# A change to a kernel

A Trainium2 kernel in raw Bass. Each change is traced through the code before it is run; then its result is given, and at the end why.

## The inputs

From the reference program:

~~~python
D_MODEL = 1024
BATCH = 1
SEQ = 512
DEPTH = 2
DN_HEADS = 8
DN_HEAD_DIM = 128
DN_WIDTH = DN_HEADS * DN_HEAD_DIM
DN_CONV = 4
DN_CHUNK = 64
SWA_Q_HEADS = 16
SWA_KV_HEADS = 2
SWA_HEAD_DIM = 64
SWA_GROUP = SWA_Q_HEADS // SWA_KV_HEADS
SWA_WIDTH = SWA_Q_HEADS * SWA_HEAD_DIM
SWA_KV_WIDTH = SWA_KV_HEADS * SWA_HEAD_DIM
WINDOW = 128
SWA_BLOCK = 128
ROPE_THETA = 500000.0
ROPE_DIM = SWA_HEAD_DIM // 4
D_FF = 2816
FFN_CONV = 3
EPS = 1e-6
IN_SIZES = (3 * DN_WIDTH, DN_WIDTH, DN_HEADS, DN_HEADS, SWA_WIDTH, SWA_KV_WIDTH, SWA_KV_WIDTH, D_MODEL, D_MODEL)
IN_TOTAL = 4 * DN_WIDTH + 2 * DN_HEADS + SWA_WIDTH + 2 * SWA_KV_WIDTH + 2 * D_MODEL
DEPTH_2 = 1
CHUNK = 64
LEFT_CHUNKS = 8
BAND_CHUNKS = LEFT_CHUNKS + 1
BAND = BAND_CHUNKS * CHUNK
N_HEADS = 8
HEAD_DIM = 64
ATTN_WIDTH = N_HEADS * HEAD_DIM
MAX_REL = 128
N_REL = CHUNK + MAX_REL
ATTN_SCALE = 1.0 / math.sqrt(HEAD_DIM)
NEG_INF = -1e30
SSM_WIDTH = 512
SSM_GROUP = 16
SSM_GROUPS = SSM_WIDTH // SSM_GROUP
def setup_inputs(seed=0):
    out = dict(first_inputs(seed))
    for name, value in second_inputs(seed + 1).items():
        if name != "x":
            out[name + "_2"] = value
    return out
def setup_inputs(seed=0):
    import zlib
    import numpy as np
    out = dict(_drawn_inputs(seed))
    spreads = {}
    factors = {'norm_mix': 4.42,
     'dn_norm': 6.836,
     'swa_q_norm': 8.0,
     'swa_k_norm': 8.0,
     'swa_sinks': 4.686,
     'norm_ffn': 2.903,
     'ffn_conv_b': 4.975,
     'norm_gain_2': 8.0,
     'rel_bias_2': 8.0,
     'ssm_a_re_2': 64.0,
     'ssm_a_im_2': 64.0,
     'ssm_log_dt_2': 64.0,
     'ssm_b_re_2': 64.0,
     'ssm_b_im_2': 64.0,
     'ssm_c_re_2': 64.0,
     'ssm_c_im_2': 64.0,
     'b_glu_2': 60.488,
     'gate_bias_2': 45.395,
     'final_gain_2': 7.925}
    for name, (base, spread) in spreads.items():
        noise = np.random.default_rng([zlib.crc32(name.encode()), seed]).standard_normal(out[name].shape)
        drawn = base * np.exp(spread * noise) if base else spread * noise
        out[name] = __import__('jax').numpy.asarray(drawn.astype(out[name].dtype))
    for name, factor in factors.items():
        out[name] = (out[name] * factor).astype(out[name].dtype)
    return out
~~~

## The kernel

This version passes the check below. Parts that the changes do not touch are left out, as marked.

~~~python
import math
from contextlib import ExitStack
import numpy as np
import concourse.bass as bass
from concourse import mybir
F32 = mybir.dt.float32
F32R = mybir.dt.float32r
I32 = mybir.dt.int32
ALU = mybir.AluOpType
ACT = mybir.ActivationFunctionType
AX_X = mybir.AxisListType.X
ds = bass.ds
P = 128
D, T, DEPTH = 1024, 512, 2
KD, TT = D // P, T // P
# ... lines 16 to 22 left out
GA_COL = SV_COL + 128
GB_COL = GA_COL + D
HD = 64
# ... lines 26 to 28 left out
MASKED = -1e30
AW = 512
NH2 = 8
N_REL = 192
NG, GC, NS = 32, 16, 64
ST = NG * NS // P
# ... lines 35 to 39 left out
LEVELS = (2, 4, 8, 16, 32, 64)
def constants():
    j, i = np.meshgrid(np.arange(P), np.arange(P), indexing="ij")
    parts = {
        "ident": (j == i),
        "ones": np.ones((P, P)),
        "block_ones": (j // HD == i // HD),
        "upto": (j <= i),
        "before": (j < i),
        "pair": (j % 2 == 0) & (i == j + 1),
    }
    for s in LEVELS:
        col = np.array([c for c in range(P) if (c // s) % 2 == 0])
        parts[f"level{s}"] = ((np.arange(P)[:, None] // s) == (col[None, :] // s + 1))
# ... lines 54 to 60 stand in the diff
    for o in range(P):
        if d[o] < half:
            swap[o + half, o] = -1
        elif d[o] < ROPE_DIM:
            swap[o - half, o] = 1
    parts["swap"] = swap
    inv = np.power(np.float32(ROPE_THETA), -np.arange(half, dtype=np.float32) / np.float32(half))
    parts["inv_freq"] = np.where(d < ROPE_DIM, inv[d % half], 0.0)[:, None]
    parts["half_pi"] = np.full((P, 1), math.pi / 2)
    parts["eps"] = np.full((P, 1), EPS)
    parity = (np.arange(P) // GC) % 2
    parts["parity"] = (parity[:, None] == (np.arange(P) // NS)[None, :])
    b_row = (np.arange(P) // NS)
    parts["b_parity"] = (b_row[:, None] == (np.arange(32) // GC)[None, :])
    parts["flip"] = (j + i == P - 1)
    parts["time"] = np.broadcast_to(np.arange(T), (P, T))
    at, n = {}, 0
    for name, a in parts.items():
        at[name] = (n, a.shape[1])
        n += a.shape[1]
    return np.ascontiguousarray(np.concatenate([a.astype(np.float32) for a in parts.values()], 1)), at
ADA, TM, SW, QKV, ADA_REST, Z, MERGE, WO, UP, DOWN, SLABS = 0, 8, 9, 14, 26, 42, 46, 62, 66, 88, 100
N_ADA, N_REST = TM - ADA, Z - ADA_REST
G_TM, G_SW, G_QKV, G_Z, G_MERGE, G_WO, G_UP, G_DOWN = 0, 2, 12, 36, 44, 76, 84, 128
RING = 2
BANKS = 4
# ... lines 87 to 89 left out
def build(nc, d, out):
    _, where = constants()
    n_const = where[SECOND][0]
    with ExitStack() as ctx:
# ... lines 94 to 96 left out
        def const(name):
            a, n = where[name]
            return cst[:, a:a + n]
        ident, ones = const("ident"), const("ones")
        x = sb("x", [P, KD, T])
        hh, hl = sb("hh", [P, KD, T], F32R), sb("hl", [P, KD, T], F32R)
        ring = sb("ring", [P, RING, 2048])
        kd = sb("kd", [P, 2, P + T])
        vs = sb("vs", [P, TT + 1, P])
        cos_t, sin_t = sb("cos_t", [P, T]), sb("sin_t", [P, T])
        pv = sb("pv", [P, 3 * P])
# ... lines 108 to 111 left out
        sink = sb("sink", [P, 16])
        at_arena = (nc.sbuf_base + 63) // 64 * 64
        split = nc.alloc_sbuf_tensor_at("split", [P, 60, T], F32R, offset=at_arena)
        big = nc.alloc_sbuf_tensor_at("big", [P, 32, T], F32, offset=at_arena)
        sq = nc.alloc_sbuf_tensor_at("sq", [P, KD, T], F32, offset=at_arena + 32 * 4 * T)
        wk = nc.alloc_sbuf_tensor_at("wk", [P, 20, T], F32, offset=at_arena + 40 * 4 * T)
        SPLIT_SQ, SPLIT_WK, SPLIT_W = 32, 40, 52
        ps = [ctx.enter_context(nc.psum_tensor(f"ps{b}", [P, T], F32)) for b in range(8)]
# ... lines 120 to 122 left out
        def over_heads(ap, n=4):
            return ap.unsqueeze(1).broadcast_to([P, n, ap.shape[1]])
# ... lines 125 to 130 left out
        def halves(pt, nk, w=P):
# ... lines 132 to 134 left out
        def products(landed, high_made, low_made, part_made, evacuated):
            def make_high(act, n, e, pt, nk=KD, i=0, step=0, per=0):
                if e == 0:
                    act.wait_ge(landed[n % RING], 16 * (n // RING + 1) + i * (16 * step // RING))
                if not isinstance(i, int) or pt + per * i >= 2:
                    act.wait_ge(part_made, pt - 1 + i * per)
                nc.scalar.activation(halves(pt, nk)[0], slot(n, nk)[:, :, e * P:(e + 1) * P], ACT.Copy).then_inc(high_made, 1)
            def make_low(eng, on, n, e, pt, nk=KD, i=0, per=0):
                eng.wait_ge(high_made, pt + 1 + i * per)
                on.tensor_tensor(halves(pt, nk)[1], slot(n, nk)[:, :, e * P:(e + 1) * P], halves(pt, nk)[0], ALU.subtract
                                 ).then_inc(low_made, 1)
            def run_ahead(make, first, count, pt0, work, nk, rounds, loop, started, ahead):
# ... lines 147 to 156 left out
                            make(ahead, t + 2 - count, pt0 + count * (rounds - 1) + t + 2, KD, 0, 0)
                        work(t, i)
                if not started:
                    one(0, 0)
                    one(1, 0)
                if rounds > 1:
                    with loop(0, rounds - 1) as i:
                        body(i, False)
                body(rounds - 1, True)
            def stage_high(act, first, count, pt0, work, nk=KD, rounds=1, started=False, ahead=None):
                def make(n, e, pt, k, i, per):
                    make_high(act, n, e, pt, k, i, per // 2, per)
                run_ahead(make, first, count, pt0, work, nk, rounds, act.Fori, started, ahead)
            def stage_low(eng, on, first, count, pt0, nk=KD, rounds=1, started=False, ahead=None):
# ... lines 171 to 187 stand in the diff
                return ins
            return make_high, make_low, stage_high, stage_low, gemm, by_token
        def merge_work(g0, part_made, evacuated, stage_high, first, nk, ahead):
            def on_act(act, m_sum, m_high, m_low, merged, bias):
                nc.scalar.sem_inc(m_low, 2)
                def work(t, i):
                    side, m, product = t // 4, t % 2, t // 2 % 2
                    if not product:
                        gt = g0 + t
                        act.wait_ge(part_made, gt + 1 + 8 * i)
                        act.wait_ge(m_low, 2 * i + m + 1)
                        nc.scalar.activation(wk[:, 8 + 2 * side + m, :], ps[gt % BANKS][:, :], ACT.Sigmoid,
                                             bias=bias(side, m, i)).then_inc(evacuated[gt % BANKS], 1)
# ... lines 201 to 205 left out
            def on_dve(dve, m_sum, m_high, m_low, merged):
                with dve.Fori(0, 4) as i:
                    for side in range(2):
                        for m in range(2):
                            gate, gt = g0 + 4 * side + m, g0 + 4 * side + 2 + m
                            a = wk[:, 8 + 2 * side + m, :]
                            dve.wait_ge(evacuated[gate % BANKS], gate // BANKS + 1 + 2 * i)
                            dve.wait_ge(part_made, gt + 1 + 8 * i)
                            nc.vector.tensor_tensor(a, a, ps[gt % BANKS][:, :], ALU.mult).then_inc(evacuated[gt % BANKS], 1)
                            if side:
                                dve.wait_ge(evacuated[gt % BANKS], gt // BANKS + 1 + 2 * i)
                                nc.vector.tensor_tensor(wk[:, 8 + m, :], wk[:, 8 + m, :], wk[:, 10 + m, :], ALU.add
                                                        ).then_inc(m_sum, 1)
                    for m in range(2):
                        dve.wait_ge(m_high, 2 * i + m + 1)
                        nc.vector.tensor_tensor(merged[1][:, ds(2 * i + m, 1), :], wk[:, 8 + m, :].unsqueeze(1),
                                                merged[0][:, ds(2 * i + m, 1), :], ALU.subtract).then_inc(m_low, 1)
            return on_act, on_dve
        def norm(sem, name, gains, shifts, whole=None):
            squared, summed, rs, scaled, high = (sem(name + s) for s in ("_squared", "_summed", "_rs", "_scaled", "_high"))
            dst = wk[:, 4:12, :] if whole is None else whole
            with nc.Block() as block:
                @block.tensor
                def _(pe):
                    for k in range(KD):
                        pe.wait_ge(squared, k + 1)
                        nc.tensor.matmul(ps[7][:, :], ones, wk[:, k % 2, :], start=(k == 0), stop=(k == KD - 1)
                                         ).then_inc(summed, 1)
                @block.scalar
                def _(act):
# ... lines 236 to 241 left out
                    nc.scalar.activation(wk[:, 2, :], ps[7][:, :], ACT.Ln, bias=eps, scale=1 / D).then_inc(rs, 1)
                    act.wait_ge(rs, 1)
                    nc.scalar.activation(wk[:, 3, :], wk[:, 2, :], ACT.Exp, scale=-0.5).then_inc(rs, 1)
                    if whole is None:
                        for k in range(KD):
                            act.wait_ge(scaled, k + 1)
                            nc.scalar.activation(hh[:, k, :], dst[:, k, :], ACT.Identity,
                                                 bias=0.0 if shifts is None else shifts[:, k:k + 1]).then_inc(high, 1)
                @block.vector
                def _(dve):
                    dve.wait_ge(rs, 2)
                    def low(k):
                        dve.wait_ge(high, k + 1)
# ... lines 255 to 267 left out
            def sem(name):
                s = st.enter_context(nc.semaphore(name))
                setup_sems.append(s.num)
                return s
# ... lines 272 to 281 left out
                def _(sp):
                    sp.dma_start(cst[:, 0:n_const], d["consts"][:, 0:n_const]).then_inc(cst_in, 16)
                    sp.dma_start(crow, d["c"].rearrange("a (k p) -> (a k) p", p=P)).then_inc(c_in, 16)
                    sp.dma_start(posi, d["positions"][0, :].partition_broadcast(P)).then_inc(pos_in, 16)
                    sp.dma_start(xt, d["x"][0].rearrange("(t p) c -> p t c", p=P)).then_inc(x_in, 16)
                @block.gpsimd
                def _(pool):
                    nc.gpsimd.memset(kd[:, :, 0:P], 0.0).then_inc(pads, 1)
                    nc.gpsimd.memset(vs[:, 0, :], 0.0).then_inc(pads, 1)
# ... lines 291 to 337 left out
        with ExitStack() as st:
            layer_sems = []
            def sem(name):
                s = st.enter_context(nc.semaphore(name))
                layer_sems.append(s.num)
                return s
# ... lines 344 to 346 left out
            high_made, low_made = sem("high_made"), sem("low_made")
            part_made = sem("part_made")
            evacuated = [sem(f"evacuated{b}") for b in range(BANKS)]
            make_high, make_low, stage_high, stage_low, gemm, by_token = products(
# ... lines 351 to 374 left out
            def load_slab(sp, l, n, i=0, step=0):
# ... lines 376 to 384 left out
                if n < TM or ADA_REST <= n < Z:
                    c0 = 256 * (n if n < TM else n - ADA_REST + N_ADA)
# ... lines 387 to 400 left out
                elif n < WO:
                    w, c0 = ((d["w_in"], GA_COL), (d["w_dn_out"], 0), (d["w_in"], GB_COL), (d["w_swa_out"], 0)
# ... lines 403 to 413 left out
            with nc.Fori(0, DEPTH) as l:
# ... lines 415 to 423 left out
                with nc.Block() as block:
                    @block.sync
                    def _(sp):
                        for n in range(RING):
                            load_slab(sp, l, n)
                        at = 0
# ... lines 430 to 474 left out
                    def _(act):
                        act.wait_ge(sink_in, 16)
                        act.wait_ge(gate_in, 32)
# ... lines 478 to 489 left out
                with nc.Block() as block:
                    @block.sync
                    def _(sp):
                        for n in range(TM + RING, QKV + RING):
                            load_slab(sp, l, n)
# ... lines 495 to 527 left out
                    def _(act):
# ... lines 529 to 545 left out
                        nc.scalar.activation(beta, ab[:, :, 8:16], ACT.Exp, scale=-1.0).then_inc(ab_act, 1)
                        act.wait_ge(ab_dve, 3)
                        nc.scalar.activation(tb, tb, ACT.Exp, scale=-1.0).then_inc(ab_act, 1)
                        act.wait_ge(ab_act, 3)
                        nc.scalar.activation(tb, tb, ACT.Ln, bias=1.0).then_inc(ab_act, 1)
# ... lines 551 to 559 left out
                        for j in range(NSW):
# ... lines 561 to 566 left out
                            act.wait_ge(part_made, G_SW + j + 1)
# ... lines 568 to 573 left out
                    def _(dve):
                        dve.wait_ge(tm_kept, 2)
                        nc.vector.tensor_tensor(ta, ab[:, :, 0:8], small[:, 8:16].unsqueeze(1).broadcast_to([P, TT, 8]),
                                                ALU.add).then_inc(ab_dve, 1)
# ... lines 578 to 582 left out
                        nc.vector.tensor_scalar(beta, beta, 1.0, None, ALU.add).then_inc(ab_dve, 1)
# ... lines 584 to 592 left out
                        def rope(j):
# ... lines 594 to 600 left out
                            nc.vector.tensor_tensor(dst, wk[:, 6 + j % 2, :], wk[:, 8, :], ALU.add).then_inc(w_rot, 1)
                        for j in range(NSW):
# ... lines 603 to 611 left out
                            nc.vector.sem_inc(evacuated[(G_SW + j) % BANKS], 1)
                            if j >= 1:
                                rope(j - 1)
                        rope(NSW - 1)
                    @block.gpsimd
                    def _(pool):
                        make_low(pool, nc.gpsimd, TM, 0, G_TM)
                        pool.wait_ge(high_made, G_TM + 2)
                        nc.gpsimd.tensor_tensor(ab_split[1], ab_raw, ab_split[0], ALU.subtract).then_inc(low_made, 1)
                        for j in range(2):
                            make_low(pool, nc.gpsimd, SW, j, G_SW + j)
                        for j in range(NSW):
                            if j + 2 < NSW:
                                make_low(pool, nc.gpsimd, SW + j // 2 + 1, j % 2, G_SW + j + 2)
                            pool.wait_ge(w_scaled, j + 1)
                            if j >= 2:
# ... lines 628 to 812 stand in the diff
                        @block.tensor
                        def _(pe):
                            nc.tensor.sem_inc(summed, 2)
                            with pe.Fori(0, tiles // 2) as i:
                                for e in range(2):
                                    pe.wait_ge(squared, 2 * i + e + 1)
                                    pe.wait_ge(scaled, 2 * i + e + 1)
                                    nc.tensor.matmul(ps[4 + e][:, :], ones, wk[:, e, :], start=True, stop=True
                                                     ).then_inc(summed, 1)
                        @block.scalar
                        def _(act):
                            exp_ln_tables()
                            nc.scalar.sem_inc(scaled, 2)
# ... lines 826 to 857 left out
                (d_p, d_pc, d_tp, d_t, d_tt, d_ttc, d_ks, d_r, d_vn, d_vnc, d_o, d_ds, d_state, d_ostored) = (
                    sem("d_" + s) for s in ("p", "pc", "tp", "t", "tt", "ttc", "ks", "r", "vn", "vnc", "o", "ds",
# ... lines 860 to 876 left out
                with nc.Block() as block:
# ... lines 878 to 885 left out
                    def _(pool):
                        with pool.Fori(0, TT) as i:
                            pool.wait_ge(d_state, 2 * i + 2)
                            pool.wait_ge(d_ostored, 2 * i + 2)
                            nc.gpsimd.tensor_copy(vc, big[:, 16:24, ds(i * P, P)]).then_inc(d_vcopied, 1)
                            for g in range(2):
                                at = 6 * i + 3 * g
                                pool.wait_ge(d_vprod, 8 * i + 4 * g + 4)
                                nc.gpsimd.tensor_tensor(L[g], L[g], over_heads(const("before")), ALU.mult).then_inc(d_pool, 1)
# ... lines 895 to 1095 left out
                with nc.Block() as block:
                    @block.sync
                    def _(sp):
                        for n in range(Z + RING, MERGE + RING):
                            load_slab(sp, l, n)
                    @block.gpsimd
                    def _(pool):
                        stage_low(pool, nc.gpsimd, Z, 8, G_Z, ahead=MERGE)
                    @block.tensor
                    def _(pe):
                        for t in range(8):
                            gemm(pe, G_Z + t, (hh, hl))
                    @block.scalar
                    def _(act):
                        def high(t):
                            act.wait_ge(z_mult, t + 1)
                            nc.scalar.activation(o_dn[0][:, t, :], wk[:, t, :], ACT.Copy).then_inc(z_high, 1)
# ... lines 1113 to 1148 left out
                    def _(pool):
                        stage_low(pool, nc.gpsimd, MERGE, 8, G_MERGE, rounds=4, started=True, ahead=WO)
# ... lines 1151 to 1157 left out
                    def _(act):
                        merge_act(act, m_sum, m_high, m_low, merged, lambda side, m, i: 0.0)
                    @block.vector
                    def _(dve):
                        merge_dve(dve, m_sum, m_high, m_low, merged)
                with nc.Block() as block:
                    @block.sync
                    def _(sp):
                        for n in range(WO + RING, UP + RING):
                            load_slab(sp, l, n)
                    @block.scalar
                    def _(act):
                        stage_high(act, WO, 8, G_WO, lambda t, i: None, started=True, ahead=UP)
                    @block.gpsimd
                    def _(pool):
                        stage_low(pool, nc.gpsimd, WO, 8, G_WO, started=True, ahead=UP)
                    @block.tensor
                    def _(pe):
                        for t in range(8):
                            gemm(pe, G_WO + t, merged)
# ... lines 1178 to 1190 left out
                with nc.Block() as block:
# ... lines 1192 to 1201 left out
                    def _(pool):
                        stage_low(pool, nc.gpsimd, UP, 8, G_UP, rounds=5, started=True, ahead=UP + 20)
                        stage_low(pool, nc.gpsimd, UP + 20, 4, G_UP + 40, started=True, ahead=DOWN)
# ... lines 1205 to 1212 left out
                    def _(dve):
                        nc.vector.sem_inc(u_mult, 4)
                        def conv(j, i=0):
                            gt = up_a(j)
                            y, bank = wk[:, 4 + j % 4, :], ps[gt % BANKS]
# ... lines 1218 to 1273 left out
                    def _(act):
                        stage_high(act, DOWN, 12, G_DOWN, lambda t, i: None, nk=DOWN_K, rounds=2, started=True)
                    @block.gpsimd
                    def _(pool):
                        stage_low(pool, nc.gpsimd, DOWN, 12, G_DOWN, nk=DOWN_K, rounds=2, started=True)
# ... lines 1279 to 1311 left out
            def sem(name):
                return st.enter_context(nc.semaphore("b_" + name))
# ... lines 1314 to 1432 left out
                    def step(ins):
                        steps[0] += 1
                        ins.then_inc(s_step, 1)
                        dve.wait_ge(s_step, steps[0])
# ... lines 1437 to 1497 left out
                def _(sp):
                    for n in range(RING, RING + 2):
                        load_slab_2(sp, n)
                @block.tensor
                def _(pe):
                    for t in range(4):
                        gemm(pe, T_U + t, (hh, hl))
                @block.gpsimd
                def _(pool):
                    stage_low(pool, nc.gpsimd, U2, 4, T_U)
                @block.scalar
                def _(act):
                    def keep(t, i):
                        act.wait_ge(part_made, T_U + t + 1)
                        nc.scalar.activation(u2[:, t, :], ps[t][:, :], ACT.Copy).then_inc(evacuated[t], 1)
                    stage_high(act, U2, 4, T_U, keep)
# ... lines 1514 to 1529 left out
                def _(sp):
                    for n in range(2 * RING, GLU2 + RING):
                        load_slab_2(sp, n)
# ... lines 1533 to 1768 left out
                def _(sp):
                    for n in range(GLU2 + RING, MERGE2 + RING):
                        load_slab_2(sp, n)
                @block.tensor
                def _(pe):
                    pe.wait_ge(g_gelu, 8)
                    for t in range(8):
                        gemm(pe, T_GLU + t, y_split, nk=4)
                @block.gpsimd
                def _(pool):
                    stage_low(pool, nc.gpsimd, GLU2, 8, T_GLU, nk=4, ahead=MERGE2)
# ... lines 1780 to 1831 left out
                def _(sp):
                    for n in range(MERGE2 + RING, WO2 + RING):
                        load_slab_2(sp, n)
                @block.tensor
                def _(pe):
                    with pe.Fori(0, 4) as i:
                        for n, rhs in enumerate(((hh, hl), attn, (hh, hl), ssm)):
                            for e in range(2):
                                gemm(pe, T_MERGE + 2 * n + e, rhs, nk=merge_k[n], i=i, per=8)
                @block.gpsimd
                def _(pool):
                    stage_low(pool, nc.gpsimd, MERGE2, 8, T_MERGE, nk=merge_k, rounds=4, started=True, ahead=WO2)
                @block.scalar
                def _(act):
                    merge_act(act, m_sum, m_high, m_low, merged,
                              lambda side, m, i: pv[:, ds(20 + 8 * side + m + 2 * i, 1)])
                @block.vector
                def _(dve):
                    merge_dve(dve, m_sum, m_high, m_low, merged)
            with nc.Block() as block:
                @block.sync
                def _(sp):
                    for n in range(WO2 + RING, SLABS2):
                        load_slab_2(sp, n)
                @block.tensor
                def _(pe):
                    for t in range(8):
                        gemm(pe, T_WO + t, merged)
                @block.scalar
                def _(act):
                    stage_high(act, WO2, 8, T_WO, lambda t, i: None, started=True)
                @block.gpsimd
                def _(pool):
                    stage_low(pool, nc.gpsimd, WO2, 8, T_WO, started=True)
# ... lines 1866 to 1874 left out
            def sem(name):
                return st.enter_context(nc.semaphore(name))
# ... lines 1877 to 1891 left out
                def _(act):
                    for n in range(2 * TT):
                        act.wait_ge(o_turned, n + 1)
                        nc.scalar.activation(rowsT[:, n // 2, (n % 2) * T:(n % 2 + 1) * T], ps[n % 4][:, :], ACT.Copy
                                             ).then_inc(o_copied, 1)
# ... lines 1897 to 1908 left out
    table, _ = constants()
# ... lines 1910 to 1918 left out
~~~

## The check

Each version is built for the chip and then run in the instruction-level simulator with its race detector on. The run must end, and the outputs must be finite and agree with the reference within bounds. A version can fail by a data race, a semaphore race, a deadlock, NaN or inf, wrong values, a read of memory that it has not written, or a refusal by the build. The simulator fills memory that was never written with NaN and refuses most reads of bytes that still belong to an earlier tile.

## Change 1, to the kernel above

~~~diff
--- before.py
+++ after.py
@@ -54,7 +54,6 @@
     q, k = np.meshgrid(np.arange(P), np.arange(2 * P), indexing="ij")
     rel = q + P - k
     parts["window"] = np.where((rel >= 0) & (rel < P), 0.0, MASKED)
-    parts["ahead"] = np.concatenate([np.full((P, P), MASKED)] + (TT - 1) * [parts["window"][:, :P]], 1)
     d = np.arange(P) % HD
     half = ROPE_DIM // 2
     swap = np.zeros((P, P))
@@ -171,17 +170,19 @@
                 def make(n, e, pt, k, i, per):
                     make_low(eng, on, n, e, pt, k, i, per)
                 run_ahead(make, first, count, pt0, lambda t, i: None, nk, rounds, eng.Fori, started, ahead)
-            def gemm(pe, gt, rhs, nk=KD, i=0, per=0, weights=None, m=P):
-                pe.wait_ge(low_made, gt + 1 + i * per)
-                if gt >= BANKS:
-                    pe.wait_ge(evacuated[gt % BANKS], gt // BANKS + i * (per // BANKS))
+            def gemm(pe, gt, rhs, nk=KD, i=0, per=0, weights=None, m=P, half=None):
+                if half != 1:
+                    pe.wait_ge(low_made, gt + 1 + i * per)
+                    if gt >= BANKS:
+                        pe.wait_ge(evacuated[gt % BANKS], gt // BANKS + i * (per // BANKS))
                 w_high, w_low = weights or halves(gt, nk)
-                for k in range(nk):
+                for k in range(nk) if half is None else range(half * nk // 2, (half + 1) * nk // 2):
                     for w, r in ((w_high, rhs[0]), (w_high, rhs[1]), (w_low, rhs[0])):
                         ins = nc.tensor.matmul(ps[gt % BANKS][0:m, :], w[:, k, :], r[:, k, :],
                                                start=(k == 0 and w is w_high and r is rhs[0]),
                                                stop=(k == nk - 1 and w is w_low))
-                ins.then_inc(part_made, 1)
+                if half != 0:
+                    ins.then_inc(part_made, 1)
             def by_token(bank, whole, n=P):
                 for t in range(TT):
                     ins = nc.tensor.transpose(bank[:, n * t:n * t + n], whole[:, t * P:(t + 1) * P], ident[0:n, 0:n])
@@ -628,185 +629,177 @@
                                 pool.wait_ge(w_rot, 2 * (j - 1))
                             nc.gpsimd.tensor_tensor(wk[:, 6 + j % 2, :], wk[:, 4 + j % 2, :], cos_t[:, :], ALU.mult
                                                     ).then_inc(w_cos, 1)
-                a_mid, a_mask = sem("a_mid"), sem("a_mask")
-                a_copied, a_scored, a_pre, a_exp, a_post, a_tp, a_tc, a_out, a_done = (
-                    sem("a_copied"), sem("a_scored"), sem("a_pre"), sem("a_exp"), sem("a_post"), sem("a_tp"),
+                a_mid = sem("a_mid")
+                a_scored, a_pre, a_exp, a_post, a_tp, a_tc, a_out, a_done = (
+                    sem("a_scored"), sem("a_pre"), sem("a_exp"), sem("a_post"), sem("a_tp"),
                     sem("a_tc"), sem("a_out"), sem("a_done"))
-                qb = big[:, 0:2, :].rearrange("p a (m t) -> p (a m) t", t=P)
-                vb = big[:, 2, 0:2 * P].rearrange("p (b c) -> p b c", b=2)
-                kb = big[:, 8, :].rearrange("p (g t) -> p g t", g=2)
-                window = big[:, 2, 2 * P:4 * P]
-                NU = 8
+                c_tap = sem("c_tap")
+                NU, LAG, QKV_TILES, SILU = 8, 3, 24, 4
+                units = NU * TT
+                def width(u):
+                    return P if u < NU else 2 * P
                 def s1(u):
-                    return big[:, 4 + u % 4, :]
+                    return big[:, 24 + u % 4, :]
+                def turned(u):
+                    return big[:, 28 + u % 2, :]
                 def st_(u, n, w=2):
-                    return big[:, 3, 16 * (u % 4) + 2 * n:16 * (u % 4) + 2 * n + w]
+                    return big[:, 30, 16 * (u % 4) + 2 * n:16 * (u % 4) + 2 * n + w]
+                def two(ap, u):
+                    return ap[:, 0:2 * width(u)].rearrange("p (j k) -> p j k", j=2)
+                def slots(t):
+                    first = 3 * (t // 2) + (2 if t % 2 else 0)
+                    return (first,) if t % 2 else (first, first + 1)
                 with nc.Block() as block:
                     @block.sync
                     def _(sp):
-                        pass
-                    @block.gpsimd
-                    def _(pool):
-                        nc.gpsimd.sem_inc(a_done, 4)
-                        with pool.Fori(0, TT) as i:
-                            pool.wait_ge(a_done, 4 * i + 4)
-                            nc.gpsimd.tensor_copy(vb, vs[:, ds(i, 2), :]).then_inc(a_copied, 1)
-                    @block.tensor
-                    def _(pe):
-                        with pe.Fori(0, TT) as i:
-                            pe.wait_ge(a_copied, 3 * i + 3)
-                            def scores(u):
-                                w, par = u // 2, u % 2
-                                if u >= 4:
-                                    pe.wait_ge(a_pre, 5 * (u - 4) + 1 + 5 * NU * i)
-                                for j in range(2):
-                                    m = 2 * w + j
-                                    ins = nc.tensor.matmul(ps[u % 4][:, 256 * j:256 * j + 256],
-                                                           qb[HD * par:HD * par + HD, m, :],
-                                                           kb[HD * par:HD * par + HD, m // 4, :],
-                                                           start=True, stop=True)
-                                ins.then_inc(a_scored, 1)
-                            def turn(u):
-                                pe.wait_ge(a_post, u + 1 + NU * i)
-                                if u >= 2:
-                                    pe.wait_ge(a_tc, u - 1 + NU * i)
-                                for n in range(4):
-                                    ins = nc.tensor.transpose(ps[4 + u % 2][:, n * P:(n + 1) * P],
-                                                              s1(u)[:, n * P:(n + 1) * P], ident)
-                                ins.then_inc(a_tp, 1)
-                            def values(u):
-                                w, par = u // 2, u % 2
-                                pe.wait_ge(a_tc, u + 1 + NU * i)
-                                if u % 2 == 0 and u >= 4:
-                                    pe.wait_ge(a_done, w - 1 + 4 + 4 * i)
-                                for j in range(2):
-                                    g = (2 * w + j) // 4
-                                    for b in range(2):
-                                        ins = nc.tensor.matmul(ps[6 + w % 2][HD * par:HD * par + HD, j * P:(j + 1) * P],
-                                                               vb[:, b, HD * g:HD * g + HD],
-                                                               wk[:, u % 2, (2 * j + b) * P:(2 * j + b + 1) * P],
-                                                               start=(b == 0), stop=(b == 1))
-                                ins.then_inc(a_out, 1)
-                            for u in range(NU + 3):
-                                if u < NU:
-                                    scores(u)
-                                if 2 <= u < NU + 2:
-                                    turn(u - 2)
-                                if u >= 3:
-                                    values(u - 3)
-                    @block.vector
-                    def _(dve):
-                        nc.vector.tensor_copy(window[:, P:2 * P], const("window")[:, P:2 * P])
-                        with dve.Fori(0, TT) as i:
-                            dve.wait_ge(a_done, 4 * i + 4)
-                            nc.vector.tensor_copy(qb, sq[:, :, ds(i * P, P)]).then_inc(a_copied, 1)
-                            nc.vector.tensor_copy(kb, kd[:, :, ds(i * P, 2 * P)]).then_inc(a_copied, 1)
-                            nc.vector.tensor_copy(window[:, 0:P], const("ahead")[:, ds(i * P, P)]).then_inc(a_mask, 1)
-                            dve.wait_ge(a_mask, i + 1)
-                            def before(u):
-                                w, par = u // 2, u % 2
-                                dve.wait_ge(a_scored, u + 1 + NU * i)
-                                if u >= 4:
-                                    dve.wait_ge(a_tp, u - 3 + NU * i)
-                                at = 5 * u + 5 * NU * i
-                                nc.vector.scalar_tensor_tensor(
-                                    out=s1(u).rearrange("p (j k) -> p j k", j=2),
-                                    in0=ps[u % 4][:, :].rearrange("p (j k) -> p j k", j=2), scalar=HD ** -0.5,
-                                    in1=over_heads(window, 2), op0=ALU.mult, op1=ALU.add).then_inc(a_pre, 1)
-                                dve.wait_ge(a_pre, at + 1)
-                                nc.vector.tensor_reduce(st_(u, 0), s1(u).rearrange("p (j k) -> p j k", j=2), AX_X, ALU.max
-                                                        ).then_inc(a_pre, 1)
-                                dve.wait_ge(a_pre, at + 2)
-                                hs = sink[:, 4 * w + par:4 * w + par + 3:2]
-                                nc.vector.tensor_tensor(st_(u, 0), st_(u, 0), hs, ALU.max).then_inc(a_pre, 1)
-                                dve.wait_ge(a_pre, at + 3)
-                                nc.vector.tensor_tensor(st_(u, 1), hs, st_(u, 0), ALU.subtract).then_inc(a_pre, 1)
-                                nc.vector.tensor_scalar(st_(u, 2), st_(u, 0), -1.0, None, ALU.mult).then_inc(a_pre, 1)
-                            def after(u):
-                                dve.wait_ge(a_exp, 3 * u + 3 + 3 * NU * i)
-                                nc.vector.tensor_tensor(st_(u, 4), st_(u, 3), st_(u, 1), ALU.add).then_inc(a_mid, 1)
-                                dve.wait_ge(a_mid, 2 * u + 1 + 2 * NU * i)
-                                nc.vector.reciprocal(st_(u, 5), st_(u, 4)).then_inc(a_mid, 1)
-                                dve.wait_ge(a_mid, 2 * u + 2 + 2 * NU * i)
-                                for j in range(2):
-                                    ins = nc.vector.tensor_scalar(s1(u)[:, 256 * j:256 * j + 256], s1(u)[:, 256 * j:256 * j + 256],
-                                                                  st_(u, 5)[:, j:j + 1], None, ALU.mult)
-                                ins.then_inc(a_post, 1)
-                            for u in range(NU + 1):
-                                if u < NU:
-                                    before(u)
-                                if u >= 1:
-                                    after(u - 1)
-                    @block.scalar
-                    def _(act):
-                        with act.Fori(0, TT) as i:
-                            def exps(u):
-                                act.wait_ge(a_pre, 5 * u + 5 + 5 * NU * i)
-                                for j in range(2):
-                                    nc.scalar.activation(s1(u)[:, 256 * j:256 * j + 256], s1(u)[:, 256 * j:256 * j + 256], ACT.Exp,
-                                                         bias=st_(u, 2)[:, j:j + 1], accum_out=st_(u, 3)[:, j:j + 1]
-                                                         ).then_inc(a_exp, 1)
-                                nc.scalar.activation(st_(u, 1), st_(u, 1), ACT.Exp).then_inc(a_exp, 1)
-                            def copies(u):
-                                act.wait_ge(a_tp, u + 1 + NU * i)
-                                if u >= 2:
-                                    act.wait_ge(a_out, u - 1 + NU * i)
-                                nc.scalar.activation(wk[:, u % 2, :], ps[4 + u % 2][:, :], ACT.Copy).then_inc(a_tc, 1)
-                            def store(w):
-                                act.wait_ge(a_out, 2 * w + 2 + NU * i)
-                                nc.scalar.activation(sq[:, 2 * w:2 * w + 2, ds(i * P, P)],
-                                                     ps[6 + w % 2][:, 0:2 * P].rearrange("p (m t) -> p m t", m=2), ACT.Copy
-                                                     ).then_inc(a_done, 1)
-                            for u in range(NU + 3):
-                                if u < NU:
-                                    exps(u)
-                                if 2 <= u < NU + 2:
-                                    copies(u - 2)
-                                if u >= 3 and (u - 3) % 2 == 1:
-                                    store((u - 3) // 2)
-                c_tap, c_silu = sem("c_tap"), sem("c_silu")
-                with nc.Block() as block:
-                    @block.sync
-                    def _(sp):
-                        for n in range(QKV + RING, QKV + 4):
-                            load_slab(sp, l, n)
-                        with sp.Fori(1, 3) as i:
-                            for n in range(QKV, QKV + 4):
-                                load_slab(sp, l, n, i, 4)
-                        for n in range(ADA_REST, ADA_REST + RING):
+                        for n in range(QKV + RING, ADA_REST + RING):
                             load_slab(sp, l, n)
                     @block.gpsimd
                     def _(pool):
-                        stage_low(pool, nc.gpsimd, QKV, 8, G_QKV, rounds=3)
+                        for t in range(QKV_TILES):
+                            make_low(pool, nc.gpsimd, QKV + t // 2, t % 2, G_QKV + t)
                     @block.tensor
                     def _(pe):
-                        with pe.Fori(0, 3) as i:
-                            for t in range(8):
-                                gemm(pe, G_QKV + t, (hh, hl), i=i, per=8)
+                        def scores(u):
+                            i, w, par = u // NU, u % NU // 2, u % 2
+                            if u >= 2:
+                                pe.wait_ge(a_pre, 5 * (u - 2) + 1)
+                            for j in range(2):
+                                m = 2 * w + j
+                                ins = nc.tensor.matmul(ps[4 + u % 2][:, width(u) * j:width(u) * (j + 1)],
+                                                       sq[HD * par:HD * par + HD, m, i * P:(i + 1) * P],
+                                                       kd[HD * par:HD * par + HD, m // 4, (i + 2) * P - width(u):(i + 2) * P],
+                                                       start=True, stop=True)
+                            ins.then_inc(a_scored, 1)
+                        def turn(u):
+                            pe.wait_ge(a_post, u + 1)
+                            if u >= 1:
+                                pe.wait_ge(a_tc, u)
+                            for n in range(2 * width(u) // P):
+                                ins = nc.tensor.transpose(ps[6][:, n * P:(n + 1) * P], s1(u)[:, n * P:(n + 1) * P], ident)
+                            ins.then_inc(a_tp, 1)
+                        def values(u):
+                            i, w, par, nb = u // NU, u % NU // 2, u % 2, width(u) // P
+                            pe.wait_ge(a_tc, u + 1)
+                            if u % 2 == 0 and u >= 2:
+                                pe.wait_ge(a_done, u // 2)
+                            for j in range(2):
+                                g, c0 = (2 * w + j) // 4, 256 * (w % 2) + P * j
+                                for b in range(nb):
+                                    ins = nc.tensor.matmul(ps[7][HD * par:HD * par + HD, c0:c0 + P],
+                                                           vs[:, i + 2 - nb + b, HD * g:HD * g + HD],
+                                                           turned(u)[:, (nb * j + b) * P:(nb * j + b + 1) * P],
+                                                           start=(b == 0), stop=(b == nb - 1))
+                            ins.then_inc(a_out, 1)
+                        def step(u):
+                            if u < units:
+                                scores(u)
+                            if LAG <= u < units + LAG:
+                                turn(u - LAG)
+                            if LAG < u <= units + LAG:
+                                values(u - LAG - 1)
+                        for t in range(QKV_TILES):
+                            gemm(pe, G_QKV + t, (hh, hl), half=0)
+                            step(slots(t)[0])
+                            gemm(pe, G_QKV + t, (hh, hl), half=1)
+                            if t % 2 == 0:
+                                step(slots(t)[1])
                     @block.vector
                     def _(dve):
-                        with dve.Fori(0, 3) as i:
-                            for t in range(8):
-                                gt = G_QKV + t
-                                y, bank = wk[:, t % 4, :], ps[gt % BANKS]
-                                dve.wait_ge(part_made, gt + 1 + 8 * i)
-                                dve.wait_ge(c_silu, t + 1 + 8 * i)
-                                w = [pv[:, ds(P + 24 * tap + t + 8 * i, 1)] for tap in range(4)]
-                                nc.vector.tensor_scalar(y, bank[:, :], w[3], None, ALU.mult).then_inc(c_tap, 1)
-                                for s in (1, 2, 3):
-                                    dve.wait_ge(c_tap, 3 * t + s + 24 * i)
-                                    nc.vector.scalar_tensor_tensor(out=y[:, s:], in0=bank[:, 0:T - s], scalar=w[3 - s],
-                                                                   in1=y[:, s:], op0=ALU.mult, op1=ALU.add
-                                                                   ).then_inc(c_tap if s < 3 else evacuated[gt % BANKS], 1)
+                        def before(u):
+                            w, par = u % NU // 2, u % 2
+                            dve.wait_ge(a_scored, u + 1)
+                            if u >= 4:
+                                dve.wait_ge(a_tp, u - 3)
+                            mask = const("window")[:, 2 * P - width(u):2 * P]
+                            nc.vector.scalar_tensor_tensor(
+                                out=two(s1(u), u), in0=two(ps[4 + u % 2], u), scalar=HD ** -0.5,
+                                in1=over_heads(mask, 2), op0=ALU.mult, op1=ALU.add).then_inc(a_pre, 1)
+                            dve.wait_ge(a_pre, 5 * u + 1)
+                            nc.vector.tensor_reduce(st_(u, 0), two(s1(u), u), AX_X, ALU.max).then_inc(a_pre, 1)
+                            dve.wait_ge(a_pre, 5 * u + 2)
+                            hs = sink[:, 4 * w + par:4 * w + par + 3:2]
+                            nc.vector.tensor_tensor(st_(u, 0), st_(u, 0), hs, ALU.max).then_inc(a_pre, 1)
+                            dve.wait_ge(a_pre, 5 * u + 3)
+                            nc.vector.tensor_tensor(st_(u, 1), hs, st_(u, 0), ALU.subtract).then_inc(a_pre, 1)
+                            nc.vector.tensor_scalar(st_(u, 2), st_(u, 0), -1.0, None, ALU.mult).then_inc(a_pre, 1)
+                        def after(u):
+                            dve.wait_ge(a_exp, 3 * u + 3)
+                            nc.vector.tensor_tensor(st_(u, 4), st_(u, 3), st_(u, 1), ALU.add).then_inc(a_mid, 1)
+                            dve.wait_ge(a_mid, 2 * u + 1)
+                            nc.vector.reciprocal(st_(u, 5), st_(u, 4)).then_inc(a_mid, 1)
+                            dve.wait_ge(a_mid, 2 * u + 2)
+                            for j in range(2):
+                                half = s1(u)[:, width(u) * j:width(u) * (j + 1)]
+                                ins = nc.vector.tensor_scalar(half, half, st_(u, 5)[:, j:j + 1], None, ALU.mult)
+                            ins.then_inc(a_post, 1)
+                        def step(u):
+                            if u < units:
+                                before(u)
+                            if 2 <= u < units + 2:
+                                after(u - 2)
+                        def conv(t):
+                            gt = G_QKV + t
+                            y, bank = big[:, t, :], ps[gt % BANKS]
+                            dve.wait_ge(part_made, gt + 1)
+                            w = [pv[:, P + 24 * tap + t:P + 24 * tap + t + 1] for tap in range(4)]
+                            nc.vector.tensor_scalar(y, bank[:, :], w[3], None, ALU.mult).then_inc(c_tap, 1)
+                            for s in (1, 2, 3):
+                                dve.wait_ge(c_tap, 3 * t + s)
+                                nc.vector.scalar_tensor_tensor(out=y[:, s:], in0=bank[:, 0:T - s], scalar=w[3 - s],
+                                                               in1=y[:, s:], op0=ALU.mult, op1=ALU.add
+                                                               ).then_inc(c_tap if s < 3 else evacuated[gt % BANKS], 1)
+                        for t in range(QKV_TILES):
+                            step(slots(t)[0])
+                            conv(t)
+                            if t % 2 == 0:
+                                step(slots(t)[1])
                     @block.scalar
                     def _(act):
-                        nc.scalar.sem_inc(c_silu, 4)
-                        def silu(t, i):
+                        def exps(u):
+                            act.wait_ge(a_pre, 5 * u + 5)
+                            for j in range(2):
+                                half = s1(u)[:, width(u) * j:width(u) * (j + 1)]
+                                nc.scalar.activation(half, half, ACT.Exp, bias=st_(u, 2)[:, j:j + 1],
+                                                     accum_out=st_(u, 3)[:, j:j + 1]).then_inc(a_exp, 1)
+                            nc.scalar.activation(st_(u, 1), st_(u, 1), ACT.Exp).then_inc(a_exp, 1)
+                        def copies(u):
+                            act.wait_ge(a_tp, u + 1)
+                            if u >= 2:
+                                act.wait_ge(a_out, u - 1)
+                            nc.scalar.activation(turned(u)[:, 0:2 * width(u)], ps[6][:, 0:2 * width(u)], ACT.Copy).then_inc(a_tc, 1)
+                        def store(w):
+                            i, m, c0 = w // 4, 2 * (w % 4), 256 * (w % 2)
+                            act.wait_ge(a_out, 2 * w + 2)
+                            nc.scalar.activation(sq[:, m:m + 2, i * P:(i + 1) * P],
+                                                 ps[7][:, c0:c0 + 2 * P].rearrange("p (m t) -> p m t", m=2), ACT.Copy
+                                                 ).then_inc(a_done, 1)
+                        def step(u):
+                            if u < units:
+                                exps(u)
+                            if LAG <= u < units + LAG:
+                                copies(u - LAG)
+                            if LAG < u <= units + LAG and (u - LAG - 1) % 2 == 1:
+                                store((u - LAG - 1) // 2)
+                        def silu(t):
                             gt = G_QKV + t
-                            act.wait_ge(evacuated[gt % BANKS], gt // BANKS + 1 + 2 * i)
-                            nc.scalar.activation(big[:, ds(t + 8 * i, 1), :], wk[:, t % 4, :].unsqueeze(1), ACT.Silu
-                                                 ).then_inc(c_silu, 1)
-                        stage_high(act, QKV, 8, G_QKV, silu, rounds=3)
+                            act.wait_ge(evacuated[gt % BANKS], gt // BANKS + 1)
+                            nc.scalar.activation(big[:, t, :], big[:, t, :], ACT.Silu)
+                        def high(t):
+                            make_high(act, QKV + t // 2, t % 2, G_QKV + t)
+                        high(0)
+                        high(1)
+                        for t in range(QKV_TILES):
+                            step(slots(t)[0])
+                            if t + 2 < QKV_TILES:
+                                high(t + 2)
+                            if t % 2 == 0:
+                                step(slots(t)[1])
+                            if t % SILU == SILU - 1 and t + 1 < QKV_TILES:
+                                for n in range(max(t - SILU, 0), t):
+                                    silu(n)
+                        for t in range(QKV_TILES - SILU - 1, QKV_TILES):
+                            silu(t)
                 def normalise(name, tiles, scale, weight):
                     squared, summed, rs, scaled = (sem(name + s) for s in ("_squared", "_summed", "_rs", "_scaled"))
                     with nc.Block() as block:
~~~

### Trace

1. The hunks in order.
- Constants: `parts["ahead"]` (512 columns) is dropped; later offsets come from `at`.
- `gemm`: new `half`. Half 0 runs k 0..3 with the waits; half 1 runs k 4..7 and increments `part_made`.
- Setup: `a_mask`, `a_copied` and `c_silu` go, as do `qb`, `kb`, `vb`, `window`. Scores move to `big[24..27]`, turned probabilities to `big[28..29]`, statistics to `big[30]`. Banks become 4/5 scores, 6 transposes, 7 values.
- The attention and QKV blocks become one: 24 tiles in banks 0..3, 32 attention units between them; conv and silu work in place in `big[0..23]`.
- sp loads slabs 16..27 statically; Pool makes lows for 24 tiles.

2. Does dropping "ahead" lose the first block's mask? Its only printed reader is removed. For u<8 `width` is 128, so keys are `kd` columns (i+2)*P-128 = 128..255 at i=0, the token block rather than the padding, and the mask is `window[:, 128:256]`. The values use `vs[:, i+2-nb+b]` = `vs[:,1]`. For u=8, i=1: keys 128..383, values `vs[1]`, `vs[2]`, mask columns 0..255. Formerly the padding keys scored about -1e30 and gave zero weight, so leaving them out gives the same softmax.

3. Does splitting the gemm break accumulation? `start` is at k=0, in half 0; `stop` at k=7, in half 1. Between the halves PE writes only banks 4..7. The Trainium skill's PSUM page states that a first matmul clears bits in its own bank only, so the open sum in bank gt%4 survives. `part_made` rises once per tile. Tile 12 waits `evacuated[0]>=3`, matching parts 0, 4 and 8.

4. Are the step numbers complete? `slots(0)`=(0,1), `slots(1)`=(2,), `slots(2)`=(3,4), `slots(22)`=(33,34), `slots(23)`=(35,). Steps are 0..35. PE reaches turn(31) at 34 and values(31) at 35; DVE reaches after(31) at 33; ACT reaches copies(31) at 34 and store(15) at 35. No unit is dropped.

5. Can the engines deadlock?
- First trips: PE does half 0 of tile 12, scores(0), half 1, scores(1). DVE does before(0), conv(0) on `part_made>=13`, before(1). ACT does high(0), high(1), exps(0) on `a_pre>=5`, then high(2) on `part_made>=13`, which is tile 12, finished after PE's step 0.
- Step 3: PE scores(3) needs `a_pre>=6` (before(1)), turn(0) needs `a_post>=1` from DVE step 2. DVE before(3) needs `a_scored>=4`; after(1) needs exps(1). ACT copies(0) needs `a_tp>=1`.
- Step 5: values(1) needs `a_tc>=2`, from ACT step 4; store(0) needs `a_out>=2`, and ACT copies(2) needs `a_out>=1`, from PE step 4. Step 6: values(2) needs `a_done>=1`, from ACT step 5.
- Middle, step 18 (t=12): scores(18) needs `a_pre>=81`, before(16); turn(15) needs `a_post>=16`, DVE step 17; values(14) needs `a_done>=7`, store(6) at step 17.
- Last: values(31) needs `a_tc>=32`, copies(31) at ACT step 34, after turn(31) at PE step 34.
PE step s depends on DVE and ACT steps below s; DVE step s on PE s and ACT s-2; ACT step s on DVE s and PE s. For high(t+2), the tile needed is t, whose second half follows PE's first step of that tile and precedes the second. conv(t) has the same place. No cycle appears.

6. Is each PSUM bank handed over? Scores(u) in 4+u%2 wait for before(u-2)'s PSUM read. turn(u) in bank 6 waits `a_tc>=u`, so copies(u-1) is finished. Bank 7 holds both column halves, so reads by store(w) could collide with the next pair; even u waits `a_done>=u//2`, all earlier stores, and odd u follows its partner before store(w) can start. Row tiles: scores of par 0 and par 1 start at SBUF rows 0 and 64 but write banks 4 and 5 respectively, so two row tiles do not meet in one bank.

7. Are the start bits in bank 7 safe? For u=8 the group j=0 finishes b=0,1 before j=1 starts, so the clear at j=1 hits no open sum. Data persist, and the two par halves lie in different quadrants.

8. Are the SBUF rings safe? `s1` has four slots: before(u) waits `a_tp>=u-3`, turn(u-4). Statistics slot u%4: before(u) at step u comes after after(u-4) at step u-2, which waited for the exps that read it. `turned` has two slots: copies(u) waits `a_out>=u-1`, values(u-2). Store writes `sq` block i, m=2(w%4)..+1, whose scores precede `a_out>=2w+2` on PE; no other unit reads those bytes.

9. Does conv still hand over cleanly? `y=big[:, t, :]` is unique to t, disjoint from slots 24..30, so the removed `c_silu` wait guarded a reuse that no longer exists. Taps wait `c_tap` 3t+1, 3t+2, 3t+3; the third shifted tap increments `evacuated`, and silu waits `gt//4+1`: t=0 → 4 on bank 0; t=23 (gt 35) → 9 on bank 3. Silu coverage: 0..2, 3..6, 7..10, 11..14, 15..18, then 19..23, each once.

10. Silu carries no `then_inc`; is its output ordered before the next block's readers? The old `c_silu` was pre-incremented by 4 and waited only to 24, so no `c_silu` wait covered the last four silus, and the last three were already ordered by the end of the `nc.Block` alone. The new code leans on that boundary alone for the last five, 19..23.

11. Weights: make_high waits `part_made>=pt-1`, make_low `high_made>=pt+1`, as before with static numbers. `landed` expects 16*(n//2+1), for slab 25 16*13, met by loads in order. The body of `load_slab` for these n is left out, as are any other holders of `big[24..30]`.

12. Operands: GpSimd touches only the weights in SBUF; static `pv` columns reach 128+72+23=223 of 384. Head mapping 4w+2j+par agrees with `sink[:, 4w+par : :2]`, and `vs`, `kd` take g=(2w+j)//4. No new operand breaks an engine rule.

13. No fault stands in the printed lines. The riskiest new access is the shared bank 7, closed by `pe.wait_ge(a_done, u // 2)`; next is unsignalled silu, closed by the block's end. The forecast is that the version passes, with residual doubt over the unseen slab waits and the use of `big` above slot 23.

Verdict before the run: it passes the check (chance of passing: 85 in 100).

### Result

The version passed the check. It also gave the right result on a Trainium2 chip.

## Why change 1 passed

A near version failed with a data race:

~~~text
PsumBankConflict: PSUM bank conflict (core 0): PE WRITE(ps7) and the earlier Activation READ(ps7) both use PSUM bank 7, partitions 0-31, and nothing orders them: the earlier instruction is Activation instruction #107 and engine PE is only synchronized with Activation instructions through #106.
Prior Instruction I-3345 : ACT Activation wait:S[a_out]>=2 out=[dt.float32@sq_51_set:[[4096, 128], [512, 2], [1, 128]]] in=[dt.float32@ps7_set:[[512, 128], [1, 256]], 0, 1, 0] func=ActivationFunctionType.Copy  update:S[a_done]++1
[cut]
~~~

From that version to this one:

~~~diff
--- before.py
+++ after.py
@@ -682,6 +682,6 @@
                             i, w, par, nb = u // NU, u % NU // 2, u % 2, width(u) // P
                             pe.wait_ge(a_tc, u + 1)
-                            if u % 2 == 0 and u >= 4:
-                                pe.wait_ge(a_done, u // 2 - 1)
+                            if u % 2 == 0 and u >= 2:
+                                pe.wait_ge(a_done, u // 2)
                             for j in range(2):
                                 g, c0 = (2 * w + j) // 4, 256 * (w % 2) + P * j
~~~

The easiest place to break is bank 7. `values(u)` puts even pairs in columns 0..255 and odd pairs in 256..511 (`c0 = 256 * (w % 2) + P * j`), which looks like double buffering. The deciding rule, from the Trainium skill's PSUM page, is that two engines may not touch one bank × quadrant at once, even at disjoint columns.

The line that keeps it right is `pe.wait_ge(a_done, u // 2)` for even `u >= 2`: before a new pair starts, every earlier `store` has finished reading bank 7. `store(w)` itself waits `a_out >= 2 * w + 2`, so it starts only after both units of its pair.

The near version waited only `u // 2 - 1`, from `u >= 4`, as if columns were separate slots. Its message names a read with `S[a_out]>=2` and 256 columns at offset 0, which is `store(0)`. The PE write is likely in `values(2)`, which then had only `a_tc >= 3`. On the scalar queue `copies(2)` comes just before `store(0)`, which fits "only synchronized ... through #106" against #107. With the line as it stands, `values(2)` needs `a_done >= 1`, so `store(0)` is done.

The rest holds too: scores in banks 4 and 5 wait on `a_pre`, bank 6 on `a_tc`, and gemm sums stay in banks 0..3.

The trace in hindsight. The forecast was right. Step 6 decided it: it asked whether the shared columns of bank 7 could collide and closed that with `a_done>=u//2`, the very line the near version weakens. The recounts agree: `a_pre>=81` for unit 18, `a_done>=7` for unit 14, silu coverage 0..23 once each, `pv` column 223. Step 11 left the body of `load_slab` and other users of `big` above slot 23 open, and step 10 rested on the end of the block ordering the unsignalled silus; the pass settles these for the version as run.

To carry over. When a change packs two alternating results into column halves of one PSUM bank, check that the writer's wait covers every outstanding read of that bank by another engine, not only the read of the same columns.
